# A change to a kernel

A Trainium2 kernel in Tile for eight cores. Each change is traced through the code before it is run; then its result is given, and at the end why.

## The inputs

From the reference program:

~~~python
D_MODEL = 1024
BATCH = 1
SEQ = 512
DEPTH = 2
GRID_W = 64
CTX_LEN = 256
HEAD_DIM = 64
ROPE_BASE = 10000.0
NORM_EPS = 1e-6
NEG_INF = -1e30
Q_BLOCK = 128
DIFF_HEADS = 4
DIFF_WIDTH = DIFF_HEADS * 2 * HEAD_DIM
NA_HEADS = 8
NA_WIDTH = NA_HEADS * HEAD_DIM
NA_MAX_ROWS = 8
NA_COLS = 16
AB_Q_COLS = DIFF_WIDTH + NA_WIDTH
AB_IN = 3 * DIFF_WIDTH + 3 * NA_WIDTH
AB_OUT = DIFF_WIDTH + NA_WIDTH
GQA_HEADS = 16
GQA_KV_HEADS = 4
GQA_GROUP = GQA_HEADS // GQA_KV_HEADS
SWA_WINDOW = 128
C_Q_COLS = GQA_HEADS * HEAD_DIM
C_KV_COLS = GQA_KV_HEADS * HEAD_DIM
C_IN = C_Q_COLS + 2 * C_KV_COLS
FFN_HIDDEN = (8 * D_MODEL + 3 * 256 - 1) // (3 * 256) * 256
N_EVEN = (DEPTH + 1) // 2
N_ODD = DEPTH // 2
kernel_name = "hybrid_diffattn_natten_swa_prefix_trunk"
_drawn_inputs = setup_float32
def setup_float32(seed: int = 0) -> dict:
    key = jax.random.key(0)
    ks = jax.random.split(key, 19)
    nrm = lambda k, shape, std: jax.random.normal(k, shape, jnp.float32) * std
    D = D_MODEL
    return {
        'x': nrm(ks[0], (BATCH, SEQ, D), 1.0),
        'c': nrm(ks[1], (BATCH, D), 1.0),
        'ctx': nrm(ks[2], (BATCH, CTX_LEN, D), 1.0),
        'c_ctx': nrm(ks[3], (D,), 1.0),
        'ada_w': nrm(ks[4], (DEPTH, D, 6 * D), 0.5 * D ** -0.5),
        'ada_b': nrm(ks[5], (DEPTH, 6 * D), 0.02),
        'norm_g': 1.0 + nrm(ks[6], (DEPTH, 2, D), 0.01),
        'w_in_ab': nrm(ks[7], (N_EVEN, D, AB_IN), D ** -0.5),
        'w_out_ab': nrm(ks[8], (N_EVEN, AB_OUT, D), AB_OUT ** -0.5),
        'diff_lambda': nrm(ks[9], (N_EVEN, 4, HEAD_DIM), 0.1),
        'diff_sub_g': 1.0 + nrm(ks[10], (N_EVEN, 2 * HEAD_DIM), 0.01),
        'na_rpb': nrm(ks[11], (N_EVEN, NA_HEADS, 2 * NA_MAX_ROWS - 1, 2 * NA_COLS - 1), 0.1),
        'w_in_c': nrm(ks[12], (N_ODD, D, C_IN), D ** -0.5),
        'w_out_c': nrm(ks[13], (N_ODD, C_Q_COLS, D), C_Q_COLS ** -0.5),
        'attn_sinks': nrm(ks[14], (N_ODD, GQA_HEADS), 0.5),
        'ffn_w1': nrm(ks[15], (DEPTH, D, FFN_HIDDEN), D ** -0.5),
        'ffn_w3': nrm(ks[16], (DEPTH, D, FFN_HIDDEN), D ** -0.5),
        'ffn_w2': nrm(ks[17], (DEPTH, FFN_HIDDEN, D), FFN_HIDDEN ** -0.5),
        'final_g': 1.0 + nrm(ks[18], (D,), 0.01),
    }
def setup_float32(seed=0):
    import zlib
    import numpy as np
    out = dict(_drawn_inputs(seed))
    spreads = {}
    factors = {'norm_g': 8.0,
     'diff_lambda': 8.0,
     'diff_sub_g': 21.95,
     'na_rpb': 8.0,
     'attn_sinks': 8.0,
     'final_g': 32.686}
    for name, (base, spread) in spreads.items():
        noise = np.random.default_rng([zlib.crc32(name.encode()), seed]).standard_normal(out[name].shape)
        drawn = base * np.exp(spread * noise) if base else spread * noise
        out[name] = jnp.asarray(drawn.astype(out[name].dtype))
    for name, factor in factors.items():
        out[name] = (out[name] * factor).astype(out[name].dtype)
    return out
def setup_inputs():
    return {k: jnp.asarray(v).astype(jnp.bfloat16) for k, v in setup_float32(0).items()}
~~~

## The kernel

This version passes the check below. Parts that the changes do not touch are left out, as marked.

~~~python
import math
import ml_dtypes
import numpy as np
import concourse.bass as bass
from concourse import mybir
from concourse.kernels.custom_comms.mesh import (
    tile_mesh_allgather_device,
    tile_mesh_alltoall_device,
)
AF = mybir.ActivationFunctionType
OP = mybir.AluOpType
AX = mybir.AxisListType
F32, F16, BF = mybir.dt.float32, mybir.dt.float16, mybir.dt.bfloat16
# ... lines 14 to 16 left out
EPS = 1e-6
NEG = -1e30
NX, NC_, NT = 512, 256, 768
LAM_INIT = 0.8 - 0.6 * math.exp(0.0)
HID = 352
KROWS = (128, 128, 96)
# ... lines 23 to 55 left out
def kernel(tc, ins, outs):
    nc = tc.nc
    V, S, P, T = nc.vector, nc.scalar, nc.gpsimd, nc.tensor
# ... lines 59 to 72 left out
    ) as wk, tc.psum_pool(name="psA", bufs=2) as psA, tc.psum_pool(
# ... lines 74 to 76 left out
    ) as dr, tc.manual_schedule():
        def big(name="S"):
            return psA.tile([128, 1024], F32, name=name, tag="S")
        def bank(name, shape, dt=F32):
            return psB.tile(shape, dt, name=name, tag="B")
        def run(gen):
            for _ in gen:
                pass
        def warm(n):
            ps = bank("warm", [128, 512])
            for _ in range(n):
                T.matmul(ps[:], lhsT=onesb, rhs=cbf[:, 0:512], start=True, stop=True)
        class Queue:
            def __init__(self):
                self.q = []
            def add(self, *gens):
                self.q.extend(gens)
            def step(self):
                while self.q:
                    try:
                        next(self.q[0])
                        return
                    except StopIteration:
                        self.q.pop(0)
            def drain(self):
                while self.q:
                    run(self.q.pop(0))
# ... lines 104 to 120 left out
        sdma = S.dma_start
        ccol = sb.tile([128, 2], BF, name="ccol")
        sdma(out=ccol[:, 0:1], in_=ins["c"].rearrange("a b -> b a"))
        sdma(out=ccol[:, 1:2], in_=ins["c_ctx"].rearrange("(a b) -> a b", b=1))
        cbf = sb.tile([128, 576], BF, name="cbf")
        dma(out=cbf[:], in_=d_bf[:, :])
        identb, mskL, mskU, namask, onesb = (
# ... lines 128 to 133 left out
        par1 = sb.tile([128, 128], BF, name="par1")
        par2 = sb.tile([9, 128], BF, name="par2")
        adaA = sb.tile([128, 2048], BF, name="adaA", tag="adaA")
        ld(adaA[:], ins["ada_w"][0, :, 0:2048])
        xtok = sb.tile([128, 6, 1024], BF, name="xtok", tag="A")
# ... lines 139 to 152 left out
        dma(out=par2[0:8, :], in_=ins["final_g"].rearrange("(a b) -> a b", b=128))
        dma(out=par2[8:9, :], in_=ins["diff_sub_g"][:, :])
        Wt = sb.tile([128, 8, 448], BF, name="Wt", tag="Wt")
        win = ins["w_in_ab"][0].rearrange("(t p) c -> p t c", p=128)
        for dst, off in ((0, 0), (64, 1024), (128, 512), (192, 2048), (384, 2560)):
            ld(Wt[:, :, dst : dst + 64], win[:, :, bass.ds(pid * 64 + off, 64)], 4)
        ld(
            Wt[:, :, 256:384],
# ... lines 161 to 165 left out
        cosT, sinT = rope[:, 0:512], rope[:, 512:1024]
        idh = sb.tile([128, 128], F16, name="idh")
        dma(out=idh[:], in_=d_h[:, :])
        rpb = dr.tile([64, 640], BF, name="rpb")
        zpad = sb.tile([64, 640], BF, name="zpad", tag="gsc")
        P.memset(zpad[:], 0.0)
        dma(
# ... lines 173 to 175 left out
            .to_broadcast([64, 465]),
        )
        lam = sb.tile([128, 256], BF, name="lam")
        dma(
            out=lam[:],
            in_=ins["diff_lambda"].rearrange("o a d -> o (a d)").to_broadcast([128, 256]),
        )
        own = sb.tile([96, 1024], BF, name="own", tag="own")
# ... lines 184 to 186 left out
        TT = sb.tile([128, 14, 64], BF, name="TT")
# ... lines 188 to 197 left out
        adaB = sb.tile([128, 4096], BF, name="adaB", tag="adaBC")
        for i in range(2):
            ld(adaB[:, i * 2048 : i * 2048 + 2048], ins["ada_w"][0, :, 2048 + i * 2048 : 4096 + i * 2048])
        def load_wout(l, gate=None):
            w = sb.tile([128, 8, 1024], BF, name=f"wout{l}", tag="wout")
# ... lines 203 to 208 left out
        def load_w13(l):
            w = sb.tile([128, 2, 8, HID], BF, name=f"w13_{l}", tag="w13")
            for k, nm in enumerate(("ffn_w1", "ffn_w3")):
# ... lines 212 to 215 left out
        def load_w2(l, ts, gate=None):
            src = ins["ffn_w2"][l].rearrange("(r j) d -> j r d", r=8)
            for t in ts:
                w = sb.tile([128, 8, 1024], BF, name=f"w2_{l}_{t}", tag="ABC"[t])
# ... lines 220 to 224 left out
                        gate,
                    )
                w2[l][t] = w
        sink = sb.tile([1, 2], BF, name="sink")
# ... lines 229 to 241 stand in the diff
        def mods_send(w, nm, name):
            ps = bank("mod_ps", [128, 2, nm, 2])
            for m in range(nm):
                T.matmul(
# ... lines 246 to 251 left out
                if m % 8 == 7:
                    yield
# ... lines 254 to 256 left out
            tile_mesh_allgather_device(
                tc, allp[:], part[:], "R p f -> S p R f", replica_groups=G, stream="m"
            )
            mod_parts[name] = allp
            yield
        def mods_recv(m0, nm, l, name):
# ... lines 263 to 266 left out
            for lo in range(0, nm, 16):
                sl = slice(lo, lo + 16)
                for x in range(2):
                    V.tensor_reduce(
                        out[:, sl, x], av[:, sl, x], axis=AX.XY, op=OP.add
                    )
                V.tensor_tensor(
                    out[:, sl],
                    out[:, sl],
                    b[:, sl].unsqueeze(2).to_broadcast([128, 16, 2]),
                    OP.add,
                )
                yield
            mod_out[name] = out
        mod_parts, mod_out = {}, {}
        def gscale(mod, m, l, n, name):
            g = sb.tile([128, 8, 2], F32, name=f"gs_{name}")
            V.scalar_tensor_tensor(
# ... lines 285 to 288 left out
                .unsqueeze(2)
                .to_broadcast([128, 8, 2]),
                OP.add,
                OP.mult,
# ... lines 293 to 295 left out
        def rsqrt(out, ps, n, mul, tg):
            v = wk.tile([128, n], F32, name="rv", tag="rv" + tg, bufs=1)
            V.tensor_scalar(v[:], ps, mul, EPS, OP.mult, OP.add)
            yield
            oi = out.bitcast(I32)
            V.tensor_scalar(oi, v[:].bitcast(I32), 1, None, OP.logical_shift_right)
            yield
            V.tensor_scalar(oi, oi, -1.0, float(0x5F3759DF), OP.mult, OP.add)
            yield
            t = wk.tile([128, n], F32, name="rn", tag="rn" + tg, bufs=1)
            for _ in range(2):
                V.scalar_tensor_tensor(t[:], out, -0.5, out, OP.mult, OP.mult)
                yield
                V.tensor_tensor(t[:], t[:], v[:], OP.mult)
# ... lines 310 to 315 stand in the diff
        ssc = sb.tile([128, 6], F32, name="ssc")
        PT1 = sb.tile([128, 128], F32, name="PT1")
        PT2 = sb.tile([128, 9], F32, name="PT2")
        onesr_ = sb.tile([128, 128], F32, name="onesr_")
        for i, t in enumerate((4, 5, 0, 1, 2, 3)):
            if t == 4:
                V.scalar_tensor_tensor(
# ... lines 323 to 326 left out
                    OP.mult,
                    OP.mult,
                    accum_out=ssc[:, t : t + 1],
                )
            else:
                S.activation(
                    junk[:], xtok[:, t, :], AF.Square, accum_out=ssc[:, t : t + 1]
                )
            ps = bank("xps", [128, 8, 128], BF)
            for k in range(8):
                T.transpose(ps[:, k, :], xtok[:, t, k * 128 : (k + 1) * 128], identb)
            V.tensor_copy(xT[:, :, t * 128 : (t + 1) * 128], ps[:])
            if i == 0:
                run(mods_send(adaA, 16, "A"))
            if i == 1:
# ... lines 342 to 350 stand in the diff
                modA = mod_out["A"]
                gsA = gscale(modA, 8, 0, 0, "A")
                shA = sb.tile([128, 8, 2], F16, name="shA")
                V.tensor_copy(shA[:], modA[:, 0:8, :])
        def xTk(k, lo, hi):
            return xT[:, k, lo:hi]
        Wmt = sb.tile([128, 2, 8, 448], F16, name="Wmt", tag="B")
        Wm = [Wmt[:, 0], Wmt[:, 1]]
        WmX, WmC = Wm
        groups = ((0, 128), (128, 256), (256, 448))
        V.tensor_scalar_mul(Wt[:, :, 0:64], Wt[:, :, 0:64], 0.125)
        rC = sb.tile([128, 6], F32, name="rC")
        rg = rsqrt(rC[:], ssc[:], 6, 1.0 / 1024, "6")
        for k in range(8):
            V.tensor_scalar_mul(WmX[:, k, 0:128], Wt[:, k, 0:128], gsA[:, k, 0:1])
            next(rg)
        V.tensor_scalar_mul(Wt[:, :, 128:192], Wt[:, :, 128:192], 0.125)
        for lo, hi in groups:
            for k in range(8):
                P.tensor_scalar(
                    WmC[:, k, lo:hi],
                    Wt[:, k, lo:hi],
                    gsA[:, k, 1:2],
                    1.0,
# ... lines 375 to 385 stand in the diff
        qb = sb.tile([128, 2, 2], F32, name="qb")
        def qk_proj(i, xc):
            lo, hi = ((0, 512), (512, 768))[xc]
            ps = bank("qkp", [128, hi - lo])
            for k in range(8):
                T.matmul(
                    ps[:],
                    lhsT=Wm[xc][:, k, i * 128 : (i + 1) * 128],
                    rhs=xTk(k, lo, hi),
# ... lines 395 to 397 left out
            return ps, lo, hi
        def qk_evac(mm, ps, lo, hi):
            V.tensor_tensor(mm[:, lo:hi], ps[:], rB[:, lo:hi], OP.mult)
        warm(4)
        p_dx = qk_proj(0, 0)
        run(rg)
        dg = sb.tile([128, 6, 128], F32, name="dg", tag="m1")
        V.tensor_tensor(
            dg[:],
            identb.unsqueeze(1).to_broadcast([128, 6, 128]),
# ... lines 408 to 413 stand in the diff
                ssb[:, lo:hi],
                lhsT=onesr_[:],
                rhs=dg[:, lo // 128 : hi // 128, :],
                start=True,
                stop=True,
# ... lines 419 to 425 stand in the diff
                T.matmul(
                    qbp[:, i, :],
                    lhsT=Wt[:, k, i * 128 : (i + 1) * 128],
                    rhs=shA[:, k, :],
# ... lines 430 to 432 left out
        V.tensor_copy(qb[:], qbp[:])
        qbr = sb.tile([128, 2], F32, name="qbr")
        V.stream_shuffle(qbr[:], qb[:, 0, :], SHUF)
        qk_evac(m1, *p_dx)
        Aq = sb.tile([128, NT], F16, name="Aq", tag="Aq")
        Bk = sb.tile([128, NT], F16, name="Bk", tag="Bk")
        Ck = sb.tile([128, NT], F16, name="Ck")
        def split(lo, hi):
            S.copy(Bk[64:128, lo:hi], qk[64:128, lo:hi])
            S.copy(Aq[0:64, lo:hi], qk[0:64, lo:hi])
            V.tensor_tensor(
                Ck[64:128, lo:hi], qk[64:128, lo:hi], Bk[64:128, lo:hi], OP.subtract
            )
            V.tensor_copy(Bk[0:64, lo:hi], Bk[64:128, lo:hi])
            V.tensor_copy(Ck[0:64, lo:hi], Ck[64:128, lo:hi])
            V.tensor_tensor(
                Aq[64:128, lo:hi], qk[0:64, lo:hi], Aq[0:64, lo:hi], OP.subtract
            )
        qn = sb.tile([128, NT], F16, name="qn", tag="qn")
        kn = sb.tile([128, NT], F16, name="kn", tag="kn")
        P.memset(qn[64:128, :], 0.0)
        P.memset(kn[64:128, :], 0.0)
        osc = sb.tile([128, 8, 64], F16, name="osc")
        P.memset(osc[64:128, :, 32:64], 0.0)
        TB = TT
        P.tensor_tensor(
            TB[:], TT[:], namask.unsqueeze(1).to_broadcast([128, 14, 64]), OP.add
        )
        def na_qk(xc, lo, hi):
            for o, r0 in ((qn, 0), (kn, 64)):
                S.activation(
                    o[0:64, lo:hi],
                    m2[r0 : r0 + 64, lo:hi],
                    AF.Identity,
                    bias=qb[r0 : r0 + 64, 1, xc : xc + 1],
                )
        shf = sb.tile([128, 512], F32, name="shf", tag="xr0")
        V.stream_shuffle(shf[:], m1[:, 0:512], SHUF)
        t1 = sb.tile([128, 512], F32, name="t1", tag="xr1")
        V.scalar_tensor_tensor(t1[:], m1[:, 0:512], qb[:, 0, 0:1], cosT, OP.add, OP.mult)
        V.scalar_tensor_tensor(shf[:], shf[:], qbr[:, 0:1], sinT, OP.add, OP.mult)
        V.tensor_tensor(qk[:, 0:512], t1[:], shf[:], OP.add)
        p_dc = qk_proj(0, 1)
        vb = sb.tile([128, 2, 192], F32, name="vb")
        vbp = bank("vbp", [128, 2, 192])
        for xc in range(2):
            for k in range(8):
                T.matmul(
                    vbp[:, xc, :],
                    lhsT=shA[:, k, xc : xc + 1].to_broadcast([128, 128]),
                    rhs=Wt[:, k, 256:448],
                    start=k == 0,
# ... lines 485 to 494 stand in the diff
            ps = bank("vps", [128, 192])
            for k in range(8):
                T.matmul(
                    ps[:],
                    lhsT=xTk(k, t * 128, (t + 1) * 128),
                    rhs=Wm[xc][:, k, 256:448],
                    start=k == 0,
                    stop=k == 7,
                )
# ... lines 504 to 512 stand in the diff
            qk_evac(m2, *p_nx)
            p_nc = qk_proj(1, 1)
            yield
            qk_evac(m2, *p_nc)
            na_qk(0, 0, 512)
            yield
            na_qk(1, 512, 768)
            yield
        bg = Queue()
        def attention(tiles):
# ... lines 523 to 526 left out
            def first(i):
                parts, s, d = tiles[i][1], st[i]["s"], st[i]
                d["nm"] = wk.tile([128, 2], F32, name="nm", tag="nm", bufs=4)
                d["l"] = wk.tile([128, 2], F32, name="l", tag="l", bufs=4)
                d["p"] = wk.tile([128, 768], F16, name="p", tag="p", bufs=3)
                if len(parts) == 1:
                    lo, hi = parts[0]
                    V.tensor_reduce(
                        d["nm"][:, 0:1], s[:, lo:hi], axis=AX.X, op=OP.max, negate=True
                    )
                else:
                    lo, hi = parts[0][0], parts[-1][1]
                    V.tensor_reduce(
                        d["nm"][:],
                        s[:, lo:hi].rearrange("p (a b) -> p a b", a=2),
# ... lines 542 to 546 left out
                for z, (lo, hi) in enumerate(parts):
                    S.activation(
                        d["p"][:, o : o + hi - lo],
                        s[:, lo:hi],
                        AF.Exp,
                        bias=d["nm"][:, z : z + 1],
                        accum_out=d["l"][:, z : z + 1],
                    )
                    o += hi - lo
            def second(i):
                parts, nkt, d = tiles[i][1], tiles[i][2], st[i]
                m = len(parts)
                r = wk.tile([128, 2], F32, name="r", tag="r", bufs=4)
                V.reciprocal(r[:, 0:m], d["l"][:, 0:m])
                w = nkt * 128 // m
                p = d["p"]
                for z in range(m):
                    sl = slice(z * w, (z + 1) * w)
                    V.tensor_scalar_mul(p[:, sl], p[:, sl], r[:, z : z + 1])
                ps = bank("pT", [128, nkt, 128], F16)
                for k in range(nkt):
                    T.transpose(ps[:, k, :], p[:, k * 128 : (k + 1) * 128], idh[:])
                d["pt"] = wk.tile([128, 6, 128], F16, name="pt", tag="pt", bufs=3)
                S.copy(d["pt"][:, 0:nkt, :], ps[:])
# ... lines 571 to 590 stand in the diff
            tile_mesh_alltoall_device(tc, dst[:], src[:], replica_groups=G, stream=stream)
            return dst
        def score(out, prods):
            for z, (l, r) in enumerate(prods):
                T.matmul(out, lhsT=l, rhs=r, start=z == 0, stop=z == len(prods) - 1)
        def pause(n):
            for _ in range(n):
                yield
        recv = {}
        def c_tile(j):
            q = slice(512 + j * 128, 640 + j * 128)
            def scores():
                s = big()
                score(s[:, 0:256], ((Aq[:, q], Bk[:, 512:768]), (Aq[:, q], Ck[:, 512:768])))
                score(s[:, 256:512], ((qn[:, q], kn[:, 512:768]),))
                return s
            def values(pt):
                ops = bank("ops", [128, 2, 128])
                for z, (c0, c1) in enumerate(((0, 128), (128, 192))):
                    M = c1 - c0
                    for y in range(2):
                        T.matmul(
                            ops[0:M, z, :],
# ... lines 614 to 618 left out
                def fin():
                    for z, M in enumerate((128, 64)):
                        V.tensor_copy(
                            osc[0:M, 4 * j : 4 * j + 4, 32 * z : 32 * z + 32],
                            ops[0:M, z, :].rearrange("p (a b) -> p a b", a=4),
                        )
                    if j == 1:
                        rc = a2a(osc, [128, 8, 64], F16, "orc", "c")
                        recv["Dc"], recv["Nc"] = rc[:, :, 0:32], rc[0:64, :, 32:64]
                return fin
            return scores, ((0, 256), (256, 512)), 4, values
        def x_tile(kind, j):
            M = 128 if kind == "D" else 64
            q = slice(j * 128, j * 128 + 128)
            def scores():
                s = big()
                for lo, hi in ((0, 512), (512, 768)):
                    if kind == "D":
                        pr = ((Aq[:, q], Bk[:, lo:hi]), (Aq[:, q], Ck[:, lo:hi]))
                    else:
                        pr = ((qn[:, q], kn[:, lo:hi]),)
                        if lo == 0:
                            pr += ((identb, TB[:, 6 - 2 * j : 14 - 2 * j, :]),)
                    score(s[:, lo:hi], pr)
                return s
            def values(pt):
                if j == 0:
                    osend[kind] = sb.tile([M, 8, 64], F16, name=f"os{kind}x", tag=f"os{kind}x")
                ops = bank("ops", [M, 128])
                for kt in range(6):
                    T.matmul(
# ... lines 650 to 655 left out
                def fin():
                    V.tensor_copy(
                        osend[kind][:, 2 * j : 2 * j + 2, :],
                        ops[:].rearrange("p (a b) -> p a b", a=2),
                    )
                    if j == 3:
                        recv[kind + "x"] = a2a(
# ... lines 663 to 675 stand in the diff
                for k in range(8):
                    T.transpose(
                        ps[:, k, :],
                        own[lo : lo + n, k * 128 : (k + 1) * 128],
                        identb[lo : lo + n, lo : lo + n],
                    )
                S.copy(r[:], ps[:])
                xres[nm] = r
                yield
# ... lines 685 to 687 left out
            V.tensor_tensor(lprod[:], lv[:, :, 0, :], lv[:, :, 1, :], OP.mult)
            V.tensor_reduce(lsum[:], lprod[:], axis=AX.X, op=OP.add)
            lexp = sb.tile([128, 2], F32, name="lexp")
            S.activation(lexp[:], lsum[:], AF.Exp)
            yield
            V.scalar_tensor_tensor(
                nlam[:], lexp[:, 1:2], -LAM_INIT, lexp[:, 0:1], OP.add, OP.subtract
            )
            V.tensor_scalar_mul(subg[:], PT2[:, 8:9], 1.0 - LAM_INIT)
            yield
        xres = {}
        nlam = sb.tile([128, 1], F32, name="nlam")
        subg = sb.tile([128, 1], F32, name="subg")
        def rms_rstd(s2, n, out):
            ps = bank("ssn", [128, n])
# ... lines 703 to 709 stand in the diff
            P.tensor_tensor(t[:], src[:], bc(gs, n), OP.mult)
            yield from rms_rstd(s2, n, r[:])
            h = sb.tile([128, 8, n], F16, name=f"h_{name}", tag=f"h{ch}")
            V.tensor_tensor(
                t[:], t[:], r[:].unsqueeze(1).to_broadcast([128, 8, n]), OP.mult
            )
            yield
            V.tensor_tensor(h[:], t[:], bc(sh, n), OP.add)
            hall = sb.tile(
                [128, 8, 8 * n], F16, name=f"ha_{name}", tag="hax" if ch == "x" else "Wt"
            )
            tile_mesh_allgather_device(
                tc,
                hall[:],
                h[:].rearrange("p k n -> p (k n)"),
                "R p f -> S p R f",
                replica_groups=G,
                stream=ch,
            )
            res.append(hall[:].rearrange("p r (k n) -> p r k n", k=8))
            yield
        def project_residual(steps, n, res, gate, name, out):
            o = sb.tile([128, 8, n], F32, name=name, tag=XR.get(name, name))
            s2 = wk.tile([128, 8, n], BF, name="s2", tag="s2" + str(n), bufs=1)
            out.extend((o, s2))
            pss = [bank("prj", [128, 4, n]) for _ in range(2)]
            one = len(steps) == 1
            for g, grp in enumerate(steps):
                last = g == len(steps) - 1
                for h in range(2):
                    ps = pss[h]
                    sl = slice(4 * h, 4 * h + 4)
                    for d in range(4):
                        for z, (w, mv) in enumerate(grp):
                            T.matmul(
# ... lines 745 to 750 left out
                        if d == 1:
                            yield
                    if not last:
                        continue
                    V.tensor_tensor(
                        o[:, sl],
                        ps[:],
                        gate[:, sl].unsqueeze(2).to_broadcast([128, 4, n]),
                        OP.mult,
                    )
                    V.tensor_tensor(o[:, sl], o[:, sl], res[:, sl], OP.add)
                    S.activation(s2[:, sl], o[:, sl], AF.Square)
                    yield
        oTs, x1s, hs = {}, {}, {"c": [], "x": []}
        def owner0_a(ch):
            n = 64 if ch == "x" else 32
            rd = recv["D" + ch]
            yield
            a = sb.tile([128, 4, n], F32, name=f"a_{ch}")
            dv = rd.rearrange("p (h s) n -> p h s n", s=2)
            V.scalar_tensor_tensor(
                a[:], dv[:, :, 1, :], nlam[:], dv[:, :, 0, :], OP.mult, OP.add
            )
            a2 = wk.tile([128, 4, n], BF, name="a2", tag="a2" + ch, bufs=1)
            V.tensor_tensor(a2[:], a[:], a[:], OP.mult)
            yield
            ps = bank("ssa", [128, 4 * n])
            T.matmul(
                ps[:],
                lhsT=onesb,
                rhs=a2[:].rearrange("p h n -> p (h n)"),
                start=True,
                stop=True,
# ... lines 784 to 790 stand in the diff
                a[:],
                subg[:],
                r[:].rearrange("p (h n) -> p h n", h=4),
                OP.mult,
                OP.mult,
            )
            oTs[ch] = oT
            yield
        def owner0_b(ch):
            n = 64 if ch == "x" else 32
            xc = 0 if ch == "x" else 1
            oT, modB = oTs[ch], mod_out["B"]
            nv = recv["N" + ch].rearrange("p (t s) n -> p t s n", s=2)
            S.copy(oT[0:64, 4:8, :], nv[:, :, 0, :])
            V.tensor_copy(oT[64:128, 4:8, :], nv[:, :, 1, :])
            yield
            out = []
            yield from project_residual(
                [[(wout[0][:, k, :], oT[:, k, :]) for k in range(8)]],
                n,
                xres[ch],
                modB[:, 0:8, xc],
                f"x1_{ch}",
                out,
            )
            x1s[ch] = out[0]
            yield
            yield from norm_mod_gather(
                *out, gsB[0][:, :, xc], modB[:, 8:16, xc], n, f"f0{ch}", ch, hs[ch]
            )
        gsB = []
        def mods_b():
            yield from mods_recv(16, 32, 0, "B")
            gsB.append(gscale(mod_out["B"], 16, 0, 1, "B"))
            yield
        Wc = sb.tile([128, 8, 256], BF, name="Wc", tag="adaA")
# ... lines 827 to 834 left out
        ada1 = sb.tile([128, 6144], BF, name="ada1", tag="adaBC")
        for i in range(3):
            sl = slice(i * 2048, i * 2048 + 2048)
            ld(ada1[:, sl], ins["ada_w"][1, :, sl], 2)
        load_w2(0, (0, 2, 1))
        bg.add(na_proj(), mods_send(adaB, 32, "B"), setup_own(), mods_b())
        attention(
            [x_tile("D", j) for j in range(4)]
            + [x_tile("N", j) for j in range(4)]
            + [c_tile(0), c_tile(1)]
        )
        bg.drain()
        def ffn13(l, hall, ch, name, out, parts=((0, 1, 2),)):
            n = 64 if ch == "x" else 32
            gs, where = [], {}
            for i, part in enumerate(parts):
                g = sb.tile(
                    [128, 8, len(part), n],
                    BF,
                    name=f"gs_{name}{i}",
                    tag=("qk" if i == 0 else "osNx") if ch == "x" else "gsc",
                )
                gs.append(g)
                for z, t in enumerate(part):
                    where[t] = g[:, :, z, :]
            V.memset(where[2][96:128], 0.0)
            N = 8 * n
            for t in range(3):
                M = KROWS[t]
                if n == 64:
                    full = big("ab")
                    pa, pb = full[0:M, 0:512], full[0:M, 512:1024]
                else:
                    full = bank("abc", [128, 512])
                    pa, pb = full[0:M, 0:256], full[0:M, 256:512]
                for w, pp in ((0, pa), (1, pb)):
                    for k in range(8):
                        T.matmul(
                            pp,
                            lhsT=w13[l][:, w, k, t * 128 : t * 128 + M],
                            rhs=hall[:, :, k, :],
                            start=k == 0,
                            stop=k == 7,
                        )
                        if k == 3:
                            yield
# ... lines 881 to 897 stand in the diff
                    if part[-1] == t:
                        k = len(part) * n
                        grecv = sb.tile(
                            [128, 8, k],
                            BF,
                            name=f"gr_{name}{i}",
                            tag=("m1" if i == 0 else "orNx") if ch == "x" else "grc",
                        )
                        tile_mesh_alltoall_device(
# ... lines 907 to 910 left out
                            stream=ch,
                        )
                        gr = grecv[:].rearrange("p s (t n) -> p s t n", n=n)
                        out.append([(t2, gr[:, :, z, :]) for z, t2 in enumerate(part)])
                yield
# ... lines 916 to 920 left out
                    for r in range(8)
                ]
                for grp in groups
            ]
# ... lines 925 to 939 stand in the diff
        gs2 = gscale(mod1, 32, 1, 1, "2")
        run(ffn13(0, hs["c"][0], "c", "0c", grc))
        w13[1] = load_w13(1)
        run(
            project_residual(
                w2_steps(0, grx), 64, x1s["x"], modB[:, 24:32, 0], "x2_0x", ox
            )
        )
        x2x = ox[0]
        run(norm_mod_gather(*ox, gs1[:, :, 0], mod1[:, 0:8, 0], 64, "a1x", "x", h1x))
        run(
            project_residual(
# ... lines 952 to 974 stand in the diff
                    dst,
                    lhsT=Wc[:, k, c0:c1],
                    rhs=hall[:, :, k, :],
                    start=k == 0,
                    stop=k == 7,
                )
        def vtrans(t0, t1):
            ps = bank("v1p", [128, t1 - t0, 64], F16)
            for t in range(t0, t1):
                T.transpose(
                    ps[:, t - t0, :],
                    vT[64:128, t * 128 : (t + 1) * 128],
                    idh[64:128, 64:128],
                )
            S.copy(v1[:, t0:t1, :], ps[:])
        psk = bank("kx", [128, 512])
# ... lines 991 to 1001 stand in the diff
        S.copy(kk[0:64, 512:768], ps[0:64, :])
        S.copy(kk[64:128, 512:768], ps[0:64, :])
        V.tensor_copy(vT[64:128, 512:768], ps[64:128, :])
# ... lines 1005 to 1007 left out
        o1 = sb.tile([128, 8, 64], F16, name="o1", tag="osDx")
        def s_tile(j, a):
            ks = [k for k in (j - 1, j, j + 1) if 0 <= k < 4]
            lo = 512 - 128 * len(ks)
            nkt = len(ks) + 2
# ... lines 1013 to 1023 stand in the diff
                gate1.append(mm)
                ms = [(i, mskL if k < j else mskU) for i, k in enumerate(ks) if k != j]
                for z, (i, mk) in enumerate(ms):
                    T.matmul(
                        s[:, lo + i * 128 : lo + (i + 1) * 128],
                        lhsT=identb,
                        rhs=mk,
                        start=False,
# ... lines 1032 to 1038 stand in the diff
                    lhsT=onesr,
                    rhs=sink[0:1, a : a + 1],
                    start=True,
                    stop=True,
                )
                return s
            def values(pt):
                if a == 0:
                    ops1.append(bank("ops1", [128, 128]))
                ops = ops1[-1]
                for z, kt in enumerate(ks + [4, 5]):
                    T.matmul(
                        ops[pr, :],
# ... lines 1052 to 1063 left out
        def load_late():
            yield
            load_w2(1, (0, 1, 2), gate1[0])
            yield
        bg.add(load_late())
        attention([s_tile(j, a) for j in range(4) for a in range(2)])
# ... lines 1070 to 1075 stand in the diff
                64,
                x2x,
                mod1[:, 16:24, 0],
                "x3",
                o3,
# ... lines 1081 to 1087 stand in the diff
                w2_steps(1, gr1), 64, o3[0], mod1[:, 40:48, 0], "x2_1x", o4
            )
# ... lines 1090 to 1100 stand in the diff
            sl = slice(4 * h, 4 * h + 4)
# ... lines 1102 to 1108 stand in the diff
            for k in range(4):
                T.transpose(yp[:, k, :], y[:, 4 * h + k, :], identb)
            yt = sb.tile([64, 512], BF, name=f"yt{h}", tag=("own", "osDx")[h])
            V.tensor_copy(yt[:], yp[:].rearrange("p k d -> p (k d)"))
            yall = sb.tile([64, 8, 512], BF, name=f"yall{h}", tag=("wout", "hax")[h])
            tile_mesh_allgather_device(
                tc, yall[:], yt[:], "R p f -> S p R f", replica_groups=G, stream="x"
            )
            dma(out=out2[:, :, h * 512 : h * 512 + 512], in_=yall[:])
~~~

## The check

Each version is built for the chip and then run in the instruction-level simulator with its race detector on. The run must end, and the outputs must be finite and agree with the reference within bounds. A version can fail by a data race, a semaphore race, a deadlock, NaN or inf, wrong values, a read of memory that it has not written, or a refusal by the build. The simulator fills memory that was never written with NaN and refuses most reads of bytes that still belong to an earlier tile. Tile gives a tile its slot at its first write; tiles of one tag take their slots in the order in which the code first writes them, while other ready work may be reordered; a deadlock over slots is found when the kernel is built. The race detector takes semaphore waits and drains, with what follows from them, as order. Queue order serves between TensorE's matmuls and transposes, except in the row-tile case below; on another engine it does not order a compute instruction's write after an earlier compute instruction's read, whatever the distance. It also counts as data races, when nothing orders them, two engines on one PSUM bank and 32-partition quadrant, reads included; two matmuls from different row tiles of one tiling mode into one bank and quadrant; and two Pool instructions in which different Q7 cores both read or both write the same 16 partitions, the cores being counted from each operand's start partition. A wait on an engine's compute instruction covers its earlier compute instructions. Most reads of SBUF or PSUM bytes last written under another tensor's name are refused, padding included.

## Change 1, to the kernel above

~~~diff
--- before.py
+++ after.py
@@ -229,13 +229,15 @@
         dma(out=sink[:], in_=ins["attn_sinks"][:, :])
         wout, w2 = [load_wout(0), None], [[None] * 3, [None] * 3]
         w13 = [load_w13(0), None]
+        S.preload_act_table_set("natural_log_exp_and_others")
+        eps = sb.tile([128, 1], F32, name="eps")
+        V.memset(eps[:], EPS)
         th = sb.tile([128, 2], F32, name="th")
-        V.memset(th[:], 0.0)
-        S.activation(th[:], th[:], AF.Tanh)
-        S.activation(th[:], ccol[:], AF.Tanh, scale=0.5)
+        S.activation(th[:], ccol[:], AF.Exp, scale=-1.0)
         sc = sb.tile([128, 2], F32, name="sc")
-        V.scalar_tensor_tensor(sc[:], th[:], 1.0, ccol[:], OP.add, OP.mult)
-        V.tensor_scalar_mul(sc[:], sc[:], 0.5)
+        V.tensor_scalar_add(th[:], th[:], 1.0)
+        V.reciprocal(th[:], th[:])
+        V.tensor_tensor(sc[:], th[:], ccol[:], OP.mult)
         s4 = sb.tile([128, 4], F16, name="s4")
         V.tensor_copy(s4[:, 0:2], sc[:])
         V.tensor_tensor(s4[:, 2:4], sc[:], s4[:, 0:2], OP.subtract)
@@ -310,6 +312,11 @@
                 yield
                 V.scalar_tensor_tensor(out, t[:], 1.5, out, OP.add, OP.mult)
                 yield
+        def rsqrt_act(out, ps, n, mul, tg):
+            v = wk.tile([128, n], F32, name="rv", tag="rv" + tg, bufs=1)
+            S.activation(v[:], ps, AF.Ln, scale=mul, bias=eps[:])
+            S.activation(out, v[:], AF.Exp, scale=-0.5)
+            yield
         xT = sb.tile([128, 8, NT], BF, name="xT", tag="C")
         junk = sb.tile([128, 1024], BF, name="junk", tag="qk")
         junk2 = sb.tile([128, 1024], BF, name="junk2", tag="m1")
@@ -342,9 +349,6 @@
                 pt1 = bank("pt1", [128, 128], BF)
                 T.transpose(pt1[:], par1[:], identb)
                 V.tensor_copy(PT1[:], pt1[:])
-                pt2 = bank("pt2", [128, 12], BF)
-                T.transpose(pt2[:, 0:9], par2[:], identb[0:9, 0:9])
-                V.tensor_copy(PT2[:], pt2[:, 0:9])
                 V.tensor_copy(onesr_[:], onesb)
             if i == 3:
                 run(mods_recv(0, 16, 0, "A"))
@@ -375,11 +379,10 @@
                     OP.mult,
                     OP.mult,
                 )
-        def scale_x(lo, hi):
-            for k in range(8):
-                S.activation(
-                    WmX[:, k, lo:hi], Wt[:, k, lo:hi], AF.Copy, scale=gsA[:, k, 0:1]
-                )
+        for k in range(8):
+            S.activation(
+                WmX[:, k, 128:256], Wt[:, k, 128:256], AF.Copy, scale=gsA[:, k, 0:1]
+            )
         qk = sb.tile([128, NT], F32, name="qk", tag="qk")
         m1 = sb.tile([128, NT], F32, name="m1", tag="m1")
         m2 = sb.tile([128, NT], F32, name="m2")
@@ -408,6 +411,8 @@
             rC[:].unsqueeze(2).to_broadcast([128, 6, 128]),
             OP.mult,
         )
+        for k in range(8):
+            V.tensor_scalar_mul(WmX[:, k, 256:448], Wt[:, k, 256:448], gsA[:, k, 0:1])
         ssb = big("ssb")
         for lo, hi in ((0, 512), (512, 768)):
             T.matmul(
@@ -419,7 +424,6 @@
             )
         rB = sb.tile([128, NT], F32, name="rB")
         S.copy(rB[:], ssb[:, 0:NT])
-        scale_x(256, 448)
         qbp = bank("qbp", [128, 2, 2])
         for i in range(2):
             for k in range(8):
@@ -485,10 +489,6 @@
                     stop=k == 7,
                 )
         S.copy(vb[:], vbp[:])
-        split(0, 512)
-        qk_evac(m1, *p_dc)
-        S.activation(qk[:, 512:768], m1[:, 512:768], AF.Identity, bias=qb[:, 0, 1:2])
-        split(512, 768)
         Vt = sb.tile([128, 6, 192], F16, name="Vt")
         def v_proj(t):
             xc = 1 if t >= 4 else 0
@@ -504,9 +504,14 @@
             vt = wk.tile([128, 192], F32, name="vt", tag="vt")
             S.activation(vt[:], ps[:], AF.Copy, scale=rC[:, t : t + 1])
             P.tensor_tensor(Vt[:, t, :], vt[:], vb[:, xc, :], OP.add)
-        for t in range(6):
+        qk_evac(m1, *p_dc)
+        for t in range(3):
             v_proj(t)
-        scale_x(128, 256)
+        split(0, 512)
+        S.activation(qk[:, 512:768], m1[:, 512:768], AF.Identity, bias=qb[:, 0, 1:2])
+        split(512, 768)
+        for t in range(3, 6):
+            v_proj(t)
         def na_proj():
             p_nx = qk_proj(1, 0)
             yield
@@ -571,20 +576,18 @@
             scores(0)
             fin = [None] * n
             for i in range(n + 3):
+                if 0 <= i - 3 < n and fin[i - 3]:
+                    fin[i - 3]()
                 if i + 1 < n:
                     scores(i + 1)
                 if i < n:
                     first(i)
+                bg.step()
                 if 0 <= i - 2 < n:
                     fin[i - 2] = tiles[i - 2][3](st[i - 2]["pt"])
                 bg.step()
                 if 0 <= i - 1 < n:
                     second(i - 1)
-                bg.step()
-                if 0 <= i - 3 < n and fin[i - 3]:
-                    fin[i - 3]()
-                bg.step()
-                bg.step()
                 bg.step()
         def a2a(src, shape, dt, name, stream, tag=None):
             dst = sb.tile(shape, dt, name=name, tag=tag or name)
@@ -663,13 +666,16 @@
                             osend[kind], [M, 8, 64], F16, f"or{kind}x", "x"
                         )[:]
                         if kind == "D":
-                            bg.add(pause(7), owner0_a("x"))
+                            bg.add(pause(4), owner0_a("x"))
                 return fin
             return scores, ((0, 768),), 6, values
         osend = {}
         def bc(ap, n):
             return ap.unsqueeze(2).to_broadcast([128, 8, n])
         def setup_own():
+            pt2 = bank("pt2", [128, 12], BF)
+            T.transpose(pt2[:, 0:9], par2[:], identb[0:9, 0:9])
+            S.copy(PT2[:], pt2[:, 0:9])
             for nm, lo, n in (("x", 0, 64), ("c", 64, 32)):
                 r = sb.tile([128, 8, n], F32, name=f"res_{nm}")
                 ps = bank("ops", [128, 8, n], BF)
@@ -703,7 +709,7 @@
             for k in range(8):
                 T.matmul(ps[:], lhsT=onesb, rhs=s2[:, k, :], start=k == 0, stop=k == 7)
             yield
-            yield from rsqrt(out, ps[:], n, 1.0 / 1024, str(n))
+            yield from rsqrt_act(out, ps[:], n, 1.0 / 1024, str(n))
         def norm_mod_gather(src, s2, gs, sh, n, name, ch, res):
             r = wk.tile([128, n], F32, name="rs", tag="rs" + str(n))
             t = wk.tile([128, 8, n], F32, name="nt", tag="nt" + str(n), bufs=1)
@@ -784,7 +790,7 @@
             )
             yield
             r = wk.tile([128, 4 * n], F32, name="ra", tag="ra" + ch, bufs=1)
-            yield from rsqrt(r[:], ps[:], 4 * n, 1.0 / 128, "a" + ch)
+            yield from rsqrt_act(r[:], ps[:], 4 * n, 1.0 / 128, "a" + ch)
             oT = sb.tile([128, 8, n], F16, name=f"oT_{ch}")
             V.scalar_tensor_tensor(
                 oT[:, 0:4, :],
@@ -881,17 +887,15 @@
                     if w == 0:
                         yield
                 tt = wk.tile([128, 512], F32, name="tt", tag="tt")
-                S.activation(tt[0:M, 0:N], pa, AF.Tanh, scale=0.5)
+                S.activation(tt[0:M, 0:N], pa, AF.Exp, scale=-1.0)
                 u = wk.tile([128, 512], F32, name="u", tag="u")
-                V.scalar_tensor_tensor(
-                    u[0:M, 0:N], tt[0:M, 0:N], 1.0, pa, OP.add, OP.mult
-                )
-                V.scalar_tensor_tensor(
+                V.tensor_scalar(tt[0:M, 0:N], tt[0:M, 0:N], 1.0, 1e37, OP.add, OP.min)
+                V.reciprocal(tt[0:M, 0:N], tt[0:M, 0:N])
+                V.tensor_tensor(u[0:M, 0:N], tt[0:M, 0:N], pa, OP.mult)
+                V.tensor_tensor(
                     where[t][0:M],
                     u[0:M, 0:N].rearrange("p (s n) -> p s n", s=8),
-                    0.5,
                     pb.rearrange("p (s n) -> p s n", s=8),
-                    OP.mult,
                     OP.mult,
                 )
                 for i, part in enumerate(parts):
@@ -925,15 +929,22 @@
         modB = mod_out["B"]
         grc, grx, oc, ox, h1c, h1x = [], [], [], [], [], []
         ob, ca = owner0_b("x"), owner0_a("c")
+        warm(3)
         for i, _ in enumerate(ob):
-            if i > 4:
-                next(ca, None)
+            if i == 5:
+                next(ca)
+                next(ca)
         run(ca)
-        run(owner0_b("c"))
+        warm(4)
+        cb = owner0_b("c")
+        for _ in range(5):
+            next(cb)
         wout[1] = load_wout(1)
-        warm(10)
+        for i, _ in enumerate(ffn13(0, hs["x"][0], "x", "0x", grx)):
+            if i >= 1:
+                next(cb, None)
+        run(cb)
         run(mods_send(ada1, 48, "C"))
-        run(ffn13(0, hs["x"][0], "x", "0x", grx))
         run(mods_recv(0, 48, 1, "C"))
         mod1 = mod_out["C"]
         gs1 = gscale(mod1, 8, 1, 0, "1")
@@ -952,23 +963,25 @@
                 w2_steps(0, grc), 32, x1s["c"], modB[:, 24:32, 1], "x2_0c", oc
             )
         )
-        run(norm_mod_gather(*oc, gs1[:, :, 1], mod1[:, 0:8, 1], 32, "a1c", "c", h1c))
+        nc1 = norm_mod_gather(*oc, gs1[:, :, 1], mod1[:, 0:8, 1], 32, "a1c", "c", h1c)
+        next(nc1)
+        warm(4)
+        run(nc1)
         h1c, h1x = h1c[0], h1x[0]
         kk = sb.tile([128, NT], F16, name="kk", tag="Aq")
         v1 = sb.tile([128, 6, 64], F16, name="v1", tag="kn")
-        q1 = sb.tile([128, 2, 512], F16, name="q1", tag="qn")
-        V.memset(q1[64:128, 0, :], 0.0)
-        V.memset(q1[0:64, 1, :], 0.0)
+        q1 = sb.tile([128, 512], F16, name="q1", tag="qn")
         vT = sb.tile([128, NT], F16, name="vT", tag="Bk")
-        def rope1(ps, outs_, rows, scale):
-            m = wk.tile([128, 512], F32, name="rm", tag="rt64", bufs=1)
+        def rope1(ps, out, rows, scale, tg):
+            m = wk.tile([128, 512], F32, name="rm", tag=tg[0], bufs=1)
             S.activation(m[0:rows], ps, AF.Copy, scale=scale)
-            sh = wk.tile([128, 512], F32, name="rsh", tag="nt64", bufs=1)
+            sh = wk.tile([128, 512], F32, name="rsh", tag=tg[1], bufs=1)
             V.stream_shuffle(sh[0:rows], m[0:rows], SHUF)
-            V.tensor_tensor(m[0:rows], m[0:rows], cosT[0:rows], OP.mult)
+            P.tensor_tensor(m[0:rows], m[0:rows], cosT[0:rows], OP.mult)
             V.tensor_tensor(sh[0:rows], sh[0:rows], sinT[0:rows], OP.mult)
-            for lo, hi, out in outs_:
-                V.tensor_tensor(out, m[lo:hi], sh[lo:hi], OP.add)
+            yield
+            V.tensor_tensor(out, m[0:rows], sh[0:rows], OP.add)
+            yield
         def proj(dst, hall, c0, c1):
             for k in range(8):
                 T.matmul(
@@ -991,11 +1004,13 @@
         proj(psk[:], h1x, 128, 256)
         psq = bank("qx", [128, 512])
         proj(psq[:], h1x, 0, 128)
-        rope1(psk[0:64, :], ((0, 64, kk[0:64, 0:512]),), 64, 1.0)
+        rk = rope1(psk[0:64, :], kk[0:64, 0:512], 64, 1.0, ("tt", "nt64"))
+        rq = rope1(psq[:], q1[:], 128, 0.125, ("rt64", "u"))
+        next(rk)
+        next(rq)
+        run(rk)
+        run(rq)
         S.copy(kk[64:128, 0:512], kk[0:64, 0:512])
-        rope1(
-            psq[:], ((0, 64, q1[0:64, 0, :]), (64, 128, q1[64:128, 1, :])), 128, 0.125
-        )
         S.copy(vT[64:128, 0:512], psk[64:128, :])
         ps = bank("kc", [128, 256])
         proj(ps[:], h1c, 128, 256)
@@ -1013,11 +1028,11 @@
             pr = slice(64 * a, 64 * a + 64)
             def scores():
                 s = big("s1")
-                q = q1[:, a, j * 128 : (j + 1) * 128]
+                q = q1[pr, j * 128 : (j + 1) * 128]
                 mm = T.matmul(
                     s[:, lo:512],
                     lhsT=q,
-                    rhs=kk[:, ks[0] * 128 : (ks[-1] + 1) * 128],
+                    rhs=kk[pr, ks[0] * 128 : (ks[-1] + 1) * 128],
                     start=True,
                     stop=False,
                 )
@@ -1032,7 +1047,7 @@
                         stop=z == len(ms) - 1,
                     )
                 T.matmul(
-                    s[:, 512:768], lhsT=q, rhs=kk[:, 512:768], start=True, stop=True
+                    s[:, 512:768], lhsT=q, rhs=kk[pr, 512:768], start=True, stop=True
                 )
                 T.matmul(
                     s[:, 768:769],
@@ -1070,6 +1085,7 @@
         bg.drain()
         r1 = a2a(o1, [128, 8, 64], F16, "r1", "x", "orDx")
         o3, h3, gr1, o4 = [], [], [], []
+        warm(4)
         run(
             project_residual(
                 [[(wout[1][:, k, :], r1[:, k, :]) for k in range(8)]],
@@ -1081,7 +1097,7 @@
             )
         )
         run(norm_mod_gather(*o3, gs2[:, :, 0], mod1[:, 24:32, 0], 64, "f1x", "x", h3))
-        warm(20)
+        warm(13)
         run(ffn13(1, h3[0], "x", "1x", gr1, ((0, 1), (2,))))
         run(
             project_residual(
@@ -1090,11 +1106,9 @@
         )
         x4, s2 = o4
         r = wk.tile([128, 64], F32, name="rs", tag="rs64")
+        t = wk.tile([128, 8, 64], F32, name="nt", tag="nt64", bufs=1)
+        P.tensor_tensor(t[:], x4[:], bc(PT2[:, 0:8], 64), OP.mult)
         run(rms_rstd(s2, 64, r[:]))
-        t = wk.tile([128, 8, 64], F32, name="nt", tag="nt64", bufs=1)
-        V.tensor_tensor(
-            t[:], x4[:], r[:].unsqueeze(1).to_broadcast([128, 8, 64]), OP.mult
-        )
         y = sb.tile([128, 8, 64], BF, name="y")
         out2 = outs[0][0].rearrange("(r p) d -> p r d", p=64)
         for h in range(2):
@@ -1102,7 +1116,7 @@
             V.tensor_tensor(
                 y[:, sl],
                 t[:, sl],
-                PT2[:, sl].unsqueeze(2).to_broadcast([128, 4, 64]),
+                r[:].unsqueeze(1).to_broadcast([128, 4, 64]),
                 OP.mult,
             )
             yp = bank("yp", [64, 4, 128], BF)
~~~

### Trace

1. The hunks in order.
- Activation table preload; new `eps` [128,1] F32; `th`/`sc` by Exp and reciprocal.
- New `rsqrt_act` with tag `rv`+tg.
- `pt2` block removed from the start-up loop.
- `scale_x` replaced by a ScalarE loop (columns 128:256) and a VectorE loop (256:448) on `WmX`.
- `split`, `qk_evac` and `v_proj` reordered.
- `attention`: `fin` moved to the top, five steps become three.
- `pause(4)`; `pt2` enters `setup_own`; rsqrt swapped in two places.
- FFN silu by Exp.
- Interleave of `owner0_b("c")` with `ffn13`; `load_wout(1)` and `mods_send(ada1…)` reordered; `warm` counts.
- `q1` becomes [128,512]; `rope1` becomes a generator with tags `tt`, `nt64`, `rt64`, `u`; score matmuls use `pr`.
- Tail order of `t` and `r`.

2. Silu of c. `th = exp(-c)`, plus 1, reciprocal, times `ccol`: c/(1+e^-c), as before. `th` is first written in full by the activation [128,2]. `V.memset(eps[:], EPS)` stands well before any `bias=eps[:]`. Functions used are Exp, Ln and fillers; the Trainium skill's ScalarE page says one set holds both exp and ln and that cheap functions are in every set.

3. `rsqrt_act`: Ln(ps/1024 + eps), then exp(-0.5·v), which is the same value. Can Ln see zero or less? ps is a sum of squares and eps is positive. Exp's error of some hundred ULP is far below bf16. The output is the same `r[:]`, all n columns. One yield instead of nine matters only to callers that count; step 8 takes those.

4. `pt2`'s move. Who reads `PT2` before the new write? `subg` reads `PT2[:, 8:9]` later in the same `setup_own`, and the tail reads 0:8. No printed line reads it between the old and new place; lines 344 to 360 in the old numbering use PT1-fed data through `gscale`, some of whose lines are left out. `n` selects norm_g rows; norm_g's count of 2·2·8 = 32 rows would sit in `par1`, while `par2` holds final_g and diff_sub_g, so `PT2` is not its source. The transpose writes 9 bf16 columns; its odd tail zero-fills column 9, inside the 12. Only 0:9 is read.

5. Scaling. `WmX[:, k, 128:256]` by ScalarE reads Wt after `V.tensor_scalar_mul(Wt[:, :, 128:192], …, 0.125)`, which precedes it in code. Columns 256:448 are scaled by VectorE before `v_proj(0)`. All three ranges 0:128, 128:256 and 256:448 are covered, each before its matmul.
`qk_evac(m1, *p_dc)` now precedes `split(0, 512)`, so p_dc's bank is freed sooner. `split(0,512)` reads `qk[:, 0:512]`, written above; `split(512,768)` follows the Identity that writes 512:768. v_proj calls are 0,1,2 then 3,4,5: all six.

6. Attention loop, n=10, i=0..12.
- i=0: scores(1), first(0), step (p_nx), step (evacuation, p_nc), second skipped as i-1=-1, step (evacuation, na_qk x).
- i=1: the first step does na_qk c. Tile 4 is the first N tile; its scores run at i=3. Written in time.
- i=2: values(0) opens `ops`; second(1) opens `pT`.
- i=3: `fin[0]` at the top evacuates `ops`. It lives shorter than before.
- i=12: fin[9], which sends "c" since c_tile(1) is tile 9.

Is `fin[i-3]` set by then? It was assigned at the previous trip. Is `st[...]["pt"]` there? values(i-2) uses second(i-2), run one trip earlier.
Can banks of tag B deadlock? Open at once: `mod_ps` across yields, one `ops`, one `pT`. Each is closed by code that does not need a later bank beyond these; the bufs line is left out, yet live counts do not rise.

7. Queue length: na_proj 4 yields, mods_send about 5, setup_own 4, mods_b about 3, pause 4, owner0_a 4. The loop gives 39 steps and `bg.drain()` finishes the rest. owner0_a("x") is added at i=6 after `recv["Dx"]` is set, behind setup_own in the FIFO, so `subg` and `nlam` precede it.

8. The new interleave. `owner0_b("c")`: yield 1 after the nv copies; project_residual with one group yields at d==1 and after evacuation for each half, yields 2 to 5. Five `next` calls therefore end after the second half's add and Square; all reads of `wout[0]` are issued. `load_wout(1)` on tag `wout` then waits only for earlier code, so there is no cycle.
`ca`: at i==5 the two nexts reach the yields after `rd` and `a2`; `run(ca)` completes `oTs["c"]` before `cb` starts. `ob` has more than six yields, so i==5 is reached.
Inside ffn13, `cb` uses one `ssn` bank while ffn13 for x uses `big`. The c gather writes tag `Wt`, whose last Wt readers are in the projection phase. Streams "c" and "x" differ, and all cores issue one order. `cb` fills `hs["c"][0]` before `ffn13(0, hs["c"][0]…)`.

9. FFN silu. Could Exp overflow? norm_g is about 8, so pa has a spread near 8 to 9, and a maximum over 1.4 million entries of some 45: e^45 is finite. Beyond that `OP.min` with 1e37 bounds the reciprocal's input. `u` = pa·sigmoid and then `pb`, one PSUM operand per instruction; shapes match the old ones. The factor 0.5 is rightly gone, since sigmoid is complete.

10. Layer 1 scores. Old `q1[:, a]` was zero on the other half, so K=128 summed only half a. Now `q1[pr, …]` against `kk[pr, …]`, K=64. Rows 64:128 of `kk` are written by `S.copy(kk[64:128, 0:512], …)` and `S.copy(kk[64:128, 512:768], …)`. `q1` is written whole by `run(rq)`. Start partitions 0 and 64 agree on both operands.

Do row tiles collide? a=0 uses rows 0-63, a=1 rows 64-127, a 64-row mode. Each tile takes a `big`, two slots, in alternation; a reuse waits on the ScalarE and VectorE readers. So two 64-row matmuls of different a never meet in one bank unordered. Within a=1's bank the sink matmul (K=1, row 0) follows `s[:, 512:768]` from rows 64-127. These are different tiling modes (32-row against 64-row), and the check's clause speaks of one mode; the bytes are disjoint, 512:768 against 768. The mask matmul has K=128, covers every row, and comes after the first score matmul in queue order. The Trainium skill warns of row tiles "of one tiling mode"; for mixed modes it does not say. This stays the sharpest residue.

11. `rope1`. rk uses tt and nt64, rq uses rt64 and u: four distinct buffers of 2048 bytes per partition, so holding both generators open cannot block a slot. `bufs=1` on `tt` and `u`, elsewhere at pool default, is a mixed setting; the wk line is left out and no printed rule refuses it. The Pool multiply is SBUF only, from partition 0. The add in the second half reads `m` after the Pool write, through a Tile wait. `next(rk)`, `next(rq)`, then both runs: `kk[0:64]` precedes its copy to 64:128.

12. Tail. `t = x4 * PT2` on Pool, then `y = t * r`; r broadcasts as [128,4,64]. The product is the same, the order commuted. `nt64` has earlier users only.

13. Weighed: no certain fault. The riskiest new access is the a=1 score at rows 64-127 sharing a bank with the K=1 sink; it closes on the modes differing, and across tiles on `s = big("s1")` alternating slots. The mixed `bufs` is the second doubt. The forecast is a pass.

Verdict before the run: it passes the check (chance of passing: 77 in 100).

### Result

The version was refused by the build.

~~~text
AssertionError: In a pool, same tags must have the same bufs, align_bytes and offset, but bufs 1 != 2 or align_bytes 32 != 32 or offset None != None for tt
~~~

## Trying a fix

Step 11 named this as mixed `bufs` and step 13 called it a doubt. The message's 1 is `rope1`'s `bufs=1`; its 2 is the default of `tag="tt"` in `ffn13`. Its 32 and None agree. Tag `u` has the same slip, unreported. Each tag needs its own count; `nt64` and `rt64` keep 1.

~~~diff
--- before.py
+++ after.py
@@ -974,7 +974,7 @@
         vT = sb.tile([128, NT], F16, name="vT", tag="Bk")
         def rope1(ps, out, rows, scale, tg):
-            m = wk.tile([128, 512], F32, name="rm", tag=tg[0], bufs=1)
+            m = wk.tile([128, 512], F32, name="rm", tag=tg[0], bufs=tg[1])
             S.activation(m[0:rows], ps, AF.Copy, scale=scale)
-            sh = wk.tile([128, 512], F32, name="rsh", tag=tg[1], bufs=1)
+            sh = wk.tile([128, 512], F32, name="rsh", tag=tg[2], bufs=tg[3])
             V.stream_shuffle(sh[0:rows], m[0:rows], SHUF)
             P.tensor_tensor(m[0:rows], m[0:rows], cosT[0:rows], OP.mult)
@@ -1005,6 +1005,6 @@
         psq = bank("qx", [128, 512])
         proj(psq[:], h1x, 0, 128)
-        rk = rope1(psk[0:64, :], kk[0:64, 0:512], 64, 1.0, ("tt", "nt64"))
-        rq = rope1(psq[:], q1[:], 128, 0.125, ("rt64", "u"))
+        rk = rope1(psk[0:64, :], kk[0:64, 0:512], 64, 1.0, ("tt", 2, "nt64", 1))
+        rq = rope1(psq[:], q1[:], 128, 0.125, ("rt64", 1, "u", 2))
         next(rk)
         next(rq)
~~~

Tags `tt` and `u` now ask for the two buffers they already have, and `nt64` and `rt64` for one, so each tag has one count and no slot is added. The four tiles stay distinct, so both generators can be open. That the default behind `u` is also 2 follows from the shared pool `wk`. The refusal came before scheduling and simulation, so a bank deadlock or a row-tile race in the 64-row scores may still show. Chance of passing: 76 in 100.

The patched version passed the check.

The run confirms that the build accepts one count per tag, `tt` and `u` at 2, `nt64` and `rt64` at 1, and that the row-tile risk in the forecast draws no report. It does not show that the slip on `u` alone would be refused, since both were mended together. The patched version was not run on a chip. The patch cures the fault for the check, adds no order and gives up no part of the change; the printed code shows no other place to mend.

## Why change 1 failed

The rule comes from the message: in a pool, same tags must have the same `bufs`, `align_bytes` and `offset`; here `bufs` differs. A tile that gives none takes the pool's value, so silence at one site and `bufs=1` at another can disagree. The FFN of layer 0 is met first, and `next(rk)` comes before `next(rq)`, so `tt` is reported and `u` is not. Before the change `rope1` named `rt64` and `nt64` itself and never touched `tt` or `u`.

On a chip. The build refuses this version, so no program exists and nothing reaches a chip.

The trace in hindsight. Step 11 stood on the fault and let it go, closing on the words "no printed rule refuses it"; step 13 ranked it only as the second doubt. The printed code pointed the other way: tags shared by two sites carry equal settings, as with `nt64` (`bufs=1` in `norm_mod_gather`, in the old `rope1` and in the tail) and `rs64` (no `bufs` at `norm_mod_gather` or the tail), while the change put `bufs=1` beside an FFN site with none. Step 11 called the setting mixed without asking which `bufs` a shared tag would take.

Step 7 miscounts one generator: `owner0_a` yields five times, not four, since `yield from rsqrt_act` adds one to its own four yields. Nothing turns on the slip, since `bg.drain()` runs whatever is left. The row-tile doubt in step 10 is in the patched version too, which passed the check.

To carry over. When a change makes one helper take its pool tag from an argument, list every allocation in that pool that uses each tag passed in and compare their `bufs`, `align_bytes` and `offset`, defaults included; an explicit value beside a defaulted one that differs is refused by the build.
